# A change to a kernel

A Trainium2 kernel in raw Bass. Each change is traced through the code before it is run; then its result is given, and at the end why.

## The inputs

From the reference program:

~~~python
D_MODEL = 2048
BATCH = 1
SEQ = 256
DEPTH = 2
MIX_WIDTH = D_MODEL
EPS = 1e-6
LRU_WIDTH = MIX_WIDTH // 2
LRU_BLOCKS = 8
LRU_BLOCK_W = LRU_WIDTH // LRU_BLOCKS
CONV_W = 4
LRU_C = 8.0
MLSTM_WIDTH = MIX_WIDTH // 2
MLSTM_HEADS = 4
MLSTM_DV = MLSTM_WIDTH // MLSTM_HEADS
MLSTM_DK = MLSTM_DV // 2
MLSTM_QK = MLSTM_HEADS * MLSTM_DK
MLSTM_CHUNK = 128
AB_IN = 2 * LRU_WIDTH + 2 * MLSTM_QK + 2 * MLSTM_WIDTH + 2 * MLSTM_HEADS
SB_HEADS = 16
SB_HEAD_DIM = MIX_WIDTH // SB_HEADS
SB_BLOCK = 128
FFN_HIDDEN = ((8 * D_MODEL // 3 + 255) // 256) * 256
kernel_name = "hybrid_rglru_mlstm_stickbreaking_adaln"
_drawn_inputs = setup_inputs
def setup_inputs(seed: int = 0) -> dict:
    key = jax.random.key(seed)
    ks = jax.random.split(key, 24)
    f32 = jnp.float32
    ne, no = (DEPTH + 1) // 2, DEPTH // 2
    def nrm(k, shape, scale):
        return jax.random.normal(k, shape, f32) * scale
    u = jax.random.uniform(ks[13], (ne, LRU_WIDTH), f32, 0.9, 0.999)
    mlstm_gate_b = jnp.stack([nrm(ks[14], (ne, MLSTM_HEADS), 0.1),
                              jax.random.uniform(ks[15], (ne, MLSTM_HEADS), f32, 3.0, 6.0)], axis=1)
    return {
        "x": nrm(ks[0], (BATCH, SEQ, D_MODEL), 1.0),
        "c": nrm(ks[1], (BATCH, D_MODEL), 1.0),
        "ada_w": nrm(ks[2], (DEPTH, 2, D_MODEL, 3 * D_MODEL), 0.5 * D_MODEL ** -0.5),
        "ada_b": nrm(ks[3], (DEPTH, 2, 3 * D_MODEL), 0.02),
        "norm_g": 1.0 + nrm(ks[4], (DEPTH, 2, D_MODEL), 0.02),
        "final_g": 1.0 + nrm(ks[5], (D_MODEL,), 0.02),
        "ffn_w1": nrm(ks[6], (DEPTH, D_MODEL, FFN_HIDDEN), D_MODEL ** -0.5),
        "ffn_w3": nrm(ks[7], (DEPTH, D_MODEL, FFN_HIDDEN), D_MODEL ** -0.5),
        "ffn_w2": nrm(ks[8], (DEPTH, FFN_HIDDEN, D_MODEL), FFN_HIDDEN ** -0.5),
        "ab_w_in": nrm(ks[9], (ne, D_MODEL, AB_IN), D_MODEL ** -0.5),
        "ab_w_out": nrm(ks[10], (ne, MIX_WIDTH, D_MODEL), MIX_WIDTH ** -0.5),
        "lru_conv_w": nrm(ks[11], (ne, CONV_W, LRU_WIDTH), CONV_W ** -0.5),
        "lru_conv_b": nrm(ks[12], (ne, LRU_WIDTH), 0.02),
        "lru_gate_w": nrm(ks[16], (ne, 2, LRU_BLOCKS, LRU_BLOCK_W, LRU_BLOCK_W), LRU_BLOCK_W ** -0.5),
        "lru_gate_b": nrm(ks[17], (ne, 2, LRU_WIDTH), 0.02),
        "lru_lambda": jnp.log(u) - jnp.log1p(-u),
        "mlstm_gate_b": mlstm_gate_b,
        "mlstm_norm_g": 1.0 + nrm(ks[18], (ne, MLSTM_WIDTH), 0.02),
        "sb_w_qkv": nrm(ks[19], (no, D_MODEL, 3 * SB_HEADS * SB_HEAD_DIM), D_MODEL ** -0.5),
        "sb_w_out": nrm(ks[20], (no, SB_HEADS * SB_HEAD_DIM, D_MODEL), (SB_HEADS * SB_HEAD_DIM) ** -0.5),
    }
def setup_inputs(seed=0):
    import zlib
    import numpy as np
    out = dict(_drawn_inputs(seed))
    spreads = {}
    factors = {'norm_g': 4.498,
     'final_g': 7.544,
     'lru_conv_b': 8.0,
     'lru_gate_b': 8.0,
     'mlstm_norm_g': 27.36}
    for name, (base, spread) in spreads.items():
        noise = np.random.default_rng([zlib.crc32(name.encode()), seed]).standard_normal(out[name].shape)
        drawn = base * np.exp(spread * noise) if base else spread * noise
        out[name] = __import__('jax').numpy.asarray(drawn.astype(out[name].dtype))
    for name, factor in factors.items():
        out[name] = (out[name] * factor).astype(out[name].dtype)
    return out
~~~

## The kernel

This version passes the check below. Parts that the changes do not touch are left out, as marked.

~~~python
from contextlib import ExitStack
import concourse.bass as bass
from concourse import mybir
ALU = mybir.AluOpType
ACT = mybir.ActivationFunctionType
AX = mybir.AxisListType
F32 = mybir.dt.float32
F32R = mybir.dt.float32r
P = 128
T = 256
D = 2048
KT = D // P
# ... lines 13 to 21 left out
GROUPS = [16, 16, 12]
CH = 4
HALF = D // 2
HK = KT // 2
NEVER = -1e30
STRIPS, STRIP = 4, 32
CREDIT = 4
# ... lines 29 to 32 left out
QUAD = 4
# ... lines 34 to 47 left out
VARIANCE_AT, SPREAD_AT = 6, 10
QUARTER = D // 4
# ... lines 50 to 55 stand in the diff
FULL_PE = {0: [("gate_sums", None)], 1: [("gate_rows", None)], 3: [("head", 0)], 5: [("head", 1)], 7: [("head", 2)], 9: [("head", 3)],
           11: [("head", 4)], 12: [("lru", 0)], 13: [("head_roots", None)], 14: [("lru", 1)],
# ... lines 58 to 74 left out
def run_stream(eng, body, between):
    def bodies(first, count, kind, pair=0, units=0, q=0, i0=0):
        with eng.Fori(0, count) as i:
            body(i + first, kind, q, i + i0, i * (units // 2) + pair, units)
    def ffn(first, layer):
        up, down, gates, values = f"up{layer}", f"down{layer}", f"gates{layer}", f"values{layer}"
# ... lines 81 to 118 left out
        else:
# ... lines 120 to 122 left out
            body(b + UP[2], down + "short", 2, 0, 70, 2, turn=True)
            body(b + UP[2] + 1, down + "short", 2, 1, 71, 2)
            body(b + UP[2] + 2, down + "short", 2, 2, 0, 0)
            body(b + UP[2] + 3, down + "short", 2, 3, 0, 0, last=True)
    between("start", None)
    between("prologue", None)
    for j in range(6):
        body(IN0 + j, FULL[j // 2], 0, j % 2, 0, 0)
    body(OUT0, "out0", 0, 0, 37, 2, True)
    body(OUT0 + 1, "out0", 0, 1, 38, 2)
    body(OUT0 + 2, "out0", 0, 2, 39, 2)
    body(OUT0 + 3, "out0", 0, 3, 40, 0, last=True)
    between("norm", 1)
    ffn(FFN0, 0)
# ... lines 137 to 147 stand in the diff
    body(OUT1, "out1", 0, 0, 85, 2, True)
    bodies(OUT1 + 1, DOWN - 2, "out1", 86, 2, i0=1)
    body(OUT1 + DOWN - 1, "out1", 0, DOWN - 1, 0, 0, last=True)
# ... lines 151 to 154 left out
    return n + (s + 2) // CH, (s + 2) % CH
def units_at(s, units, kind=""):
# ... lines 157 to 164 stand in the diff
def splits_ahead(n, s, kind, units, raw_start):
    if kind in FULL:
# ... lines 167 to 178 left out
def token_down(kind):
    return kind[:5] == "down1"
def is_pair(kind):
    return kind[:5] == "gates" or kind[:6] == "values"
# ... lines 183 to 193 left out
    return fresh and kind in NORM_OF
def raw_start_next(units, last):
    return last and units >= 0
def bass_trunk(nc, xT, c_row, wts, ada, ada_b, norm_g, wgate, conv, lru_w, lru_b, lam, gate_b, mnorm_g, final_g, rows, out):
    with ExitStack() as ctx:
# ... lines 199 to 202 left out
        ps = ctx.enter_context(nc.psum_tensor("ps", [P, 8, 512], F32))
# ... lines 204 to 213 left out
        whigh = sb("whigh", [P, 4, HALF], F32R)
        wlow = sb("wlow", [P, 4, HALF], F32R)
# ... lines 216 to 219 left out
        work = sb("work", [P, 34, T])
# ... lines 221 to 252 left out
        names = """c_loaded c_spread norm_consts_loaded small_loaded lru_w_loaded stored
# ... lines 254 to 264 left out
            masks_ready strips_clear strip_pick_ready gates_summed gate_halves gate_rows forget_abs forget_exp forget_log
            decay_rows rows_written rows_spread rstd_written gate_cols gate_cols_read m_scores_raw m_weights m_masked m_scored m_products m_floor_ready m_den_abs m_normed
# ... lines 267 to 273 stand in the diff
        O, X, Y = (work[:, i:i + 8, :] for i in (8, 16, 24))
        GW, XC = lru_space[:, 0:8, :], lru_space[:, 8:16, :]
        def flat(ap):
            return ap.rearrange("p a t -> p (a t)")
        silu_gates = flat(work[:, 0:4, :]).rearrange("p (j n) -> p j n", j=2)
        hidden_tokens = flat(work[:, 4:8, :]).rearrange("p (j n) -> p j n", j=2)
        blocks_turned = flat(work[:, 8:12, :])
        hidden_landing = work[:, 28:32, :]
        def work_tile(i):
            return flat(work[:, bass.ds(i, 1), :])
        vtok = [flat(work[:, 16 + 4 * j:20 + 4 * j, :]) for j in range(2)]
        m_weight = flat(work[:, 24:27, :])[:, 0:T + P]
        m_score = flat(work[:, 24:27, :])[:, T + P:2 * (T + P)]
# ... lines 287 to 289 left out
            return head2_squares[:, :] if h == 2 else work[:, 30 + h, :]
# ... lines 291 to 296 stand in the diff
            return tuple(work_r[:, i + 3 * w:i + 3 * w + 3, :].rearrange("p a t -> p (a t)").rearrange("p (h n) -> p h n", h=2) for i in (28, 16))
        def s_tmp(w):
            return flat(work[:, 22 + 3 * w:25 + 3 * w, :]).rearrange("p (h n) -> p h n", h=2)
# ... lines 300 to 302 left out
        head_rstd = flat(mid_space[:, HM:HM + 2, :, :].rearrange("p a b t -> p (a b) t")).rearrange("p (h t) -> p h t", h=HM)
# ... lines 304 to 306 left out
        x_tokens = flat(work[:, 12:28, :]).rearrange("p (j n) -> p j n", j=2)
        gate_row = flat(x[:, 0:8, :])
        final_row = flat(x[:, 8:16, :])
        scaled_sum = flat(work[:, 28:32, :]).rearrange("p (j n) -> p j n", j=2)
# ... lines 311 to 364 left out
        def _(sp):
# ... lines 366 to 376 left out
            def full_body(n):
                for s in range(CH):
                    sp.wait_ge(S["halves_multiplied"], n * 8 + 2 * s + 2 + CREDIT)
# ... lines 380 to 386 left out
            def body(n, kind, q, i, pair, units, fresh=False, inner={}, last=False, turn=False, stage=None):
                if kind in FULL:
                    return full_body(n)
                for s in range(CH):
                    if units >= 0:
                        held = place_of(s, starts_raw(kind, fresh))
                        if starts_raw(kind, fresh) and held < 2:
                            sp.wait_ge(S["halves_multiplied"], n * 8 + 2 * held + 2 + CREDIT)
                        else:
                            sp.wait_ge(S["low_ready"], n * 8 + 2 * held + 2)
                        chunk = place_of(s, raw_start_next(units, last)) + CH + KT
                        sp.dma_start(raw[:, s, :], wts[bass.ds(n * CH + chunk, 1), :, :].rearrange("a p n -> p (a n)"))\
                          .then_inc(weight_loaded[s], 16)
                    for u in units_at(s, units, kind):
                        sp.wait_ge(S["unit_done"], pair * 2 + u + 1)
                        sp.dma_start(adaw[:, u % 2, :], ada[bass.ds(pair * 2 + u, 1), :, :].rearrange("a p n -> p (a n)"))\
                          .then_inc(ada_loaded[u % 2], 16)
# ... lines 404 to 437 left out
        def _(pool):
# ... lines 439 to 450 left out
            def squares(norm):
                done = 31 * (norm - 1)
                pool.wait_ge(S["variance_ready"], norm)
                pool.wait_ge(S["chunks_evicted"], LAST_UPDATE[norm] * CH + 1 + CREDIT)
                pool.memset(squares_sum, 0.0).then_inc(S["square_step"], 1)
                def squared(m):
                    xm = x[:, bass.ds(m, 1), :].rearrange("p a t -> p (a t)")
                    pool.wait_ge(S["chunks_evicted"], m + LAST_UPDATE[norm] * CH + 1 + CREDIT)
                    pool.wait_ge(S["square_step"], m * 2 + done + 1)
                    pool.tensor_tensor(square, xm, xm, ALU.mult).then_inc(S["square_step"], 1)
                with pool.Fori(0, KT - 1) as m:
                    squared(m)
                    pool.wait_ge(S["square_step"], m * 2 + done + 2)
                    pool.tensor_tensor(squares_sum, squares_sum, square, ALU.add).then_inc(S["square_step"], 1)
            def between(name, c):
# ... lines 466 to 473 left out
                elif name == "scores":
                    for w in range(2):
                        pool.wait_ge(S["s_softplus"], c * 2 + w + 1)
                        for h in range(2):
                            for block in (slice(0, P), slice(T, T + P)):
                                m = s_soft(w)[:, h, block]
                                pool.affine_select(out=m, in_=m, compare_op=ALU.is_gt, fill=0.0, base=0,
                                                   pattern=[[1, P]], channel_multiplier=-1).then_inc(S["s_masked"], 1)
# ... lines 482 to 489 left out
        def _(act):
# ... lines 491 to 502 left out
            def tokens_tile(norm, m):
                if m >= 12:
                    act.wait_ge(S["chunks_evicted"], LAST_UPDATE[norm] * CH + m + 1 + CREDIT)
                act.activation(tokens[:, m, 0:T], x[:, m, :], ACT.Copy, scale=slope[:, m:m + 1]).then_inc(S["tokens_ready"], 1)
            def full_body(n, kind, i):
                for s in range(CH):
# ... lines 509 to 515 left out
                    act.wait_ge(S["halves_multiplied"], n * 8 + 2 * s + 2 + CREDIT)
                    if kind == "o":
                        act.activation(O[:, m, :], chunk, ACT.Tanh, scale=0.5).then_inc(S["chunks_evicted"], 1)
# ... lines 519 to 526 left out
            def body(n, kind, q, i, pair, units, fresh=False, inner={}, last=False, turn=False, stage=None):
                if kind in FULL:
                    return full_body(n, kind, i)
                for s in range(CH):
                    if last and s == (2 if token_down(kind) else CH - 1):
# ... lines 532 to 534 left out
                    spare = last and token_down(kind)
                    if token_down(kind) and q == 0 and i == 0:
                        rows_stage(s)
                    if turn and s == 0 and not is_pair(kind):
                        tile, count = turned_quad(kind, q, i)
# ... lines 540 to 547 stand in the diff
                        act.activation(mid[:, tile:tile + QUAD, 0, :], hidden_landing, ACT.Copy).then_inc(S["hidden_high"], QUAD)
                    if kind[:5] == "gates" and s == 3:
                        tile, count = quad(kind, q, i)
                        act.wait_ge(S["halves_multiplied"], n * 8 + 8 + CREDIT)
                        act.wait_ge(S["chunks_evicted"], n * CH + CREDIT)
# ... lines 553 to 556 left out
                        act.sem_inc(S["chunks_evicted"], CH)
                    if raw_start_next(units, last):
                        norm = NORM_BEHIND[kind]
                        if s == 0:
                            act.wait_ge(S["slope_ready"], norm + KT)
                            act.wait_ge(S["chunks_evicted"], LAST_UPDATE[norm] * CH + 12 + CREDIT)
                            act.activation(tokens[:, :, T], mod_vec(3 * norm), ACT.Copy).then_inc(S["tokens_ready"], 1)
                        for m in TOKEN_TILES[s][0]:
                            tokens_tile(norm, m)
                    if kind in STORED and not (starts_raw(kind, fresh) and s < 2):
# ... lines 567 to 573 stand in the diff
                        if starts_raw(kind, fresh) and s == 1:
                            act.activation(work[:, 2, :], work[:, 0, :], ACT.Silu, bias=raw_col[:, 0:1]).then_inc(S["silu_ready"], 1)
                        else:
# ... lines 577 to 582 stand in the diff
                        for m in TOKEN_TILES[s][1]:
                            tokens_tile(norm, m)
                    for stage_ in inner.get(s, ()):
                        between(*stage_)
            def norm(i):
                act.wait_ge(S["chunks_evicted"], LAST_UPDATE[i] * CH + KT + CREDIT)
                act.activation(last_square, x[:, KT - 1, :], ACT.Square).then_inc(S["last_squared"], 1)
                act.wait_ge(S["variance_ready"], i + 1)
                act.activation(rstd[:, :], ps[:, 7, 0:2], ACT.Sqrt, scale=1.0 / D, bias=epsb[:, 0:1]).then_inc(S["std_ready"], 1)
                tokens_tile(i, KT - 1)
                for k in range(KT):
# ... lines 594 to 599 stand in the diff
                    act.wait_ge(S["hidden_ready"], turned_quad(kind, q, i)[1])
                for a, b in [(a, b) for a in range(4) for b in range(4)][first:behind]:
                    src = blocks_turned[32 * a:32 * a + 32, :].rearrange("f (j m c) -> f m j c", j=2, m=QUAD)[:, :, :, 32 * b:32 * b + 32]
                    dst = hidden_landing[32 * b:32 * b + 32, :, :].rearrange("f m (j t) -> f m j t", t=P)[:, :, :, 32 * a:32 * a + 32]
                    act.activation(dst, src, ACT.Copy).then_inc(S["blocks_moved"], 1)
# ... lines 605 to 613 left out
            def last_tokens():
                for j in range(2):
# ... lines 616 to 620 left out
                    for first, width in OUT_PARTS[:2]:
                        part = x_tokens[:, j, first:first + width]
                        act.activation(part, part, ACT.Copy, scale=rstd[:, j:j + 1]).then_inc(S["final_ready"], 1)
            def between(name, c):
                if name == "start":
                    act.sem_inc(S["high_ready"], OUT0 * 8)
# ... lines 627 to 630 left out
                elif name == "prologue":
# ... lines 632 to 640 left out
                    act.activation(tri_r[:, :], tri[:, :], ACT.Copy).then_inc(S["masks_ready"], 1)
                    act.activation(minus_r[:, :], minus[:, :], ACT.Copy).then_inc(S["masks_ready"], 1)
                    act.activation(ident_r[:, :], ident[:, :], ACT.Copy).then_inc(S["masks_ready"], 1)
                    act.activation(shut_r[:, :], shut[:, :], ACT.Copy).then_inc(S["masks_ready"], 1)
                    act.wait_ge(S["variance_ready"], 1)
                    act.activation(rstd_full, ps[:, 7, 0:T], ACT.Sqrt, scale=1.0 / D, bias=epsb[:, 0:1]).then_inc(S["std_ready"], 1)
                    for dst, src in ((wg[:, :, :], wgate), (convw[:, :, :], conv), (lrub[:, :, :], lru_b), (lamb[:, :], lam),
                                     (gb[:, :], gate_b), (mng[:, :], mnorm_g)):
                        act.dma_start(dst, src).then_inc(S["small_loaded"], 16)
# ... lines 650 to 653 left out
                    for b in range(4):
                        act.wait_ge(S["qk_summed"], b + 1)
                        act.activation(flat(work[:, 2 * b:2 * b + 2, :]), ps[:, b, :], ACT.Copy).then_inc(S["chunks_evicted"], 1)
                elif name == "gate_sums":
                    act.wait_ge(S["gates_summed"], 1)
                    act.wait_ge(S["strips_clear"], 1)
                    for j in range(STRIPS):
                        rows_j = slice(j * STRIP, j * STRIP + 2 * HM)
                        act.activation(gate_sum[rows_j, :], ps[rows_j, 4, 0:T], ACT.Copy).then_inc(S["gate_halves"], 1)
                elif name == "gate_rows":
                    act.dma_start(flat(GW), lru_w).then_inc(S["lru_w_loaded"], 16)
                    act.wait_ge(S["lam_abs"], 1)
                    act.activation(lamt[:, 1, :], lamt[:, 0, :], ACT.Exp, scale=-1.0).then_inc(S["lam_exp"], 1)
                    act.wait_ge(S["forget_abs"], 1)
                    act.activation(row(2), row(1), ACT.Exp, scale=-1.0).then_inc(S["forget_exp"], 1)
# ... lines 669 to 708 left out
                elif name == "mlstm_low":
                    for j in range(0, 8, 4):
                        act.wait_ge(S["m_out"], j + 4)
                        act.activation(mid[:, j:j + 4, 0, :], O[:, j:j + 4, :], ACT.Copy).then_inc(S["m_high"], 1)
                elif name == "lru":
                    act.wait_ge(S["lam_ready"], 1)
                    for n in (2 * c, 2 * c + 1):
# ... lines 716 to 718 left out
                        act.activation(r, r, ACT.Tanh, scale=0.5, bias=lrub[:, 0, n:n + 1]).then_inc(S["lru_tanh"], 1)
# ... lines 720 to 736 left out
                elif name == "scores":
# ... lines 738 to 743 left out
                    for w in range(2):
                        act.wait_ge(S["s_exp1"], c * 2 + w + 1)
                        act.activation(s_tmp(w), s_tmp(w), ACT.Ln, bias=ones[:, 0:1]).then_inc(S["s_log"], 1)
                elif name == "soft_parts":
                    for w in range(2):
                        act.wait_ge(S["s_masked"], (c * 2 + w) * 4 + 4)
                        act.activation(s_parts(w)[0], s_soft(w), ACT.Copy).then_inc(S["s_soft_high"], 1)
                elif name in ("sums", "last_sums"):
                    for w in range(2):
                        act.wait_ge(S["s_logits"], c * 2 + w + 1)
                        act.activation(s_tmp(w), ps[:, 4 + 2 * w:6 + 2 * w, 0:T + P], ACT.Exp).then_inc(S["s_probs"], 1)
                elif name in ("values", "last_values"):
                    for w in range(2):
                        act.wait_ge(S["s_out"], c * 2 + w + 1)
                        act.activation(mid[:, bass.ds(c * 4 + 2 * w, 2), 0, :],
                                       ps[:, 4 + 2 * w, :].rearrange("p (h t) -> p h t", h=2), ACT.Copy).then_inc(S["s_high"], 1)
            run_stream(act, body, between)
        @block.vector
        def _(dve):
# ... lines 763 to 772 left out
            def add_unit(place, u, first):
                if u == 0 and first is not None:
                    dve.wait_ge(S["mod_added"], first)
                dve.tensor_tensor_reduce(out=place, in0=place, in1=cact[:, :], scale=1.0, scalar=0.0, op0=ALU.mult,
                                         op1=ALU.add, accum_out=dots[:, u:u + 1]).then_inc(S["unit_done"], 1)
            def add_to_mod(first, units):
                dve.wait_ge(S["unit_done"], first + units + 2)
                columns = mod[:, bass.ds(first, units)]
                dve.tensor_tensor(columns, columns, dots[:, 0:units], ALU.add).then_inc(S["mod_added"], units)
# ... lines 782 to 787 left out
            def sum_halves(dst, s):
                dve.tensor_reduce(dst, halves_sum(s), AX.X, ALU.add).then_inc(S["chunks_evicted"], 1)
            def update_x(n, s, kind, q, i):
# ... lines 791 to 797 left out
                dve.scalar_tensor_tensor(tmp, ps[:, s, 0:T], gate, xm, ALU.mult, ALU.add).then_inc(S["half_added"], 1)
                dve.wait_ge(S["half_added"], count + 1)
                dve.scalar_tensor_tensor(xm, ps[:, s, T:2 * T], gate, tmp, ALU.mult, ALU.add).then_inc(S["chunks_evicted"], 1)
# ... lines 801 to 819 left out
            def body(n, kind, q, i, pair, units, fresh=False, inner={}, last=False, turn=False, stage=None):
                if kind in FULL:
                    return full_body(n, kind)
                for s in range(CH):
# ... lines 824 to 838 left out
                    if not is_pair(kind) and not token_down(kind):
                        dve.wait_ge(S["halves_multiplied"], n * 8 + 2 * s + 2 + CREDIT)
                    if kind[:6] == "values" and s == 3:
                        tile, count = quad(kind, q, i)
                        dve.wait_ge(S["halves_multiplied"], n * 8 + 8 + CREDIT)
# ... lines 844 to 848 left out
                        dve.wait_ge(S["chunks_evicted"], n * CH + CREDIT)
                        dve.sem_inc(S["chunks_evicted"], CH)
                    elif is_pair(kind) or last and token_down(kind):
                        pass
                    elif token_down(kind):
                        if s < 2:
                            dve.wait_ge(S["chunks_evicted"], n * CH + s + CREDIT)
                            dve.sem_inc(S["chunks_evicted"], 1)
                        elif s == 3 and not (q == 2 and i == 2):
                            token_update(n, q, i)
                    elif kind in STORED:
                        first, tiles, number, numbers, factor = STORED[kind]
                        dst = work_tile(i * tiles + (first + s))
                        if raw_start and s < 2:
                            rescaled(NORM_OF[kind], dst, s)
                            dve.wait_ge(S["raw_scaled"], 2 * (NORM_OF[kind] - 1) + s + 1)
# ... lines 865 to 879 stand in the diff
                            if raw_start and s == 0:
                                rescaled(NORM_OF[kind], work[:, 0, :], 0)
                                dve.wait_ge(S["raw_scaled"], 2 * (NORM_OF[kind] - 1) + 1)
                                dve.sem_inc(S["chunks_evicted"], 1)
                            else:
                                sum_halves(work[:, j, :], s)
                        else:
# ... lines 887 to 889 left out
                            if raw_start and s == 1:
                                rescaled(NORM_OF[kind], work[:, 4, :], 1)
                                dve.wait_ge(S["raw_scaled"], 2 * (NORM_OF[kind] - 1) + 2)
                                dve.sem_inc(S["chunks_evicted"], 1)
# ... lines 894 to 896 left out
                            else:
                                sum_halves(work[:, 4 + j, :], s)
                                dve.wait_ge(S["silu_ready"], count + 1)
                                dve.wait_ge(S["chunks_evicted"], n * CH + s + 1 + CREDIT)
# ... lines 901 to 912 left out
                    if kind[:6] == "values" and s == 3 and i < PAIRS[q] - 1:
# ... lines 914 to 916 left out
                        dve.transpose(blocks_turned, flat(work[:, 4:8, :])).then_inc(S["blocks_ready"], 1)
# ... lines 918 to 937 left out
            def x_stage(first):
                for a, b in [(a, b) for a in range(4) for b in range(4)][first:first + 2]:
                    src = x[32 * a:32 * a + 32, :, :].rearrange("p k (j t) -> p k j t", j=2)[:, :, :, 32 * b:32 * b + 32]
                    dst = x_tokens[32 * b:32 * b + 32, :, :].rearrange("p j (k f) -> p k j f", f=P)[:, :, :, 32 * a:32 * a + 32]
                    dve.transpose(dst, src).then_inc(S["x_turned"], 1)
            def token_bank(i):
                return i % 2 * 2
            def scale_tokens(i, j):
                def blocks(ap):
                    return ap.rearrange("t (m p) -> t m p", p=P)
                gates = gate_row.rearrange("t (p m) -> t m p", m=KT)[:, 4 * i:4 * i + 4, :]
                dve.tensor_tensor(blocks(scaled_sum[:, j, :]), blocks(ps[:, token_bank(i) + j, :]), gates, ALU.mult)\
                   .then_inc(S["token_scaled"], 1)
            def add_tokens(q, i, j):
                dve.wait_ge(S["token_scaled"], 2 * (q * DOWN + i) + j + 1)
                part = x_tokens[:, j, quarter(i)]
                dve.tensor_tensor(part, part, scaled_sum[:, j, :], ALU.add).then_inc(S["token_added"], 1)
            def token_update(n, q, i):
                dve.wait_ge(S["gate_spread"], 16)
                dve.wait_ge(S["x_turned"], 4 * 4)
                dve.wait_ge(S["halves_multiplied"], n * 8 + 8 + CREDIT)
# ... lines 959 to 961 left out
                dve.sem_inc(S["chunks_evicted"], 2)
# ... lines 963 to 978 left out
            def last_tokens():
                for j in range(2):
# ... lines 981 to 985 left out
                    dve.tensor_reduce(rstd[:, j:j + 1], square_sums[:, j, :], AX.X, ALU.add).then_inc(S["last_summed"], 1)
# ... lines 987 to 1047 left out
            def between(name, c):
# ... lines 1049 to 1185 left out
                elif name == "lru_out":
                    dve.wait_ge(S["chunks_evicted"], (IN0 + 4) * CH + c + 1 + CREDIT)
# ... lines 1188 to 1193 left out
                elif name == "scores":
                    for w in range(2):
                        z = ps[:, 4 + 2 * w:6 + 2 * w, 0:T + P]
                        dve.wait_ge(S["s_log"], c * 2 + w + 1)
                        dve.scalar_tensor_tensor(s_soft(w), z, 0.0, s_tmp(w), ALU.max, ALU.add).then_inc(S["s_softplus"], 1)
                elif name == "soft_parts":
                    for w in range(2):
                        high, low = s_parts(w)
                        dve.wait_ge(S["s_soft_high"], c * 2 + w + 1)
                        dve.tensor_tensor(low, s_soft(w), high.bitcast(F32), ALU.subtract).then_inc(S["s_soft_low"], 1)
# ... lines 1204 to 1211 left out
        def _(pe):
            def fresh_half(n, kind):
                src = mid if kind[:3] == "out" else hn
                pe.wait_ge(S["chunks_evicted"], n * CH + 2)
                pe.wait_ge(S["low_ready"], n * 8 + 3)
                for kk in range(KT):
                    if kk == HK:
                        pe.wait_ge(S["low_ready"], n * 8 + 4)
                    if kind == "out0":
                        if kk == 0:
                            pe.wait_ge(S["lru_in"], LT)
                        pe.wait_ge(S["mixer_low"], kk // 4 + 1 if kk < 8 else kk - 8 + 3)
                    elif kind == "out1":
# ... lines 1225 to 1228 left out
                        pe.wait_ge(S["s_low"], kk // 2 + 1 + 2)
                    w = slice(kk % HK * P, kk % HK * P + P)
                    for s in range(2):
                        half = 2 * s + kk // HK
# ... lines 1233 to 1272 left out
            def token_products(src, kk, j, bank_, half, k, final, spare=False):
                tok = slice(j * P, j * P + P)
                high, low = split_place(half, HALF, spare)
                w = slice(k * 512, k * 512 + 512)
                for first, a, b in ((kk == 0, 0, high), (False, 0, low), (False, 1, high)):
                    ins = pe.matmul(ps[:, bank_, :], src[:, kk, a, tok], b[:, w], start=first, stop=kk == final and a == 1,
                                    skip_group_check=True)
                return ins
            def tokens_body(n, kind, q, i, turn, inner, last, stage):
# ... lines 1282 to 1299 stand in the diff
                                ins = token_products(mid if down else hn, kk, j, first_bank + j, (2 * s + h) % 4, k, 3 * CH - 1 if short else KT - 1)
                        ins.then_inc(S["halves_multiplied"], 1)
                        if turn and s == 0 and h == 0 and down:
                            turn_quad(kind, q, i)
                    for stage_ in inner.get(s, ()):
# ... lines 1305 to 1314 left out
            def start_tile(k):
# ... lines 1316 to 1328 left out
                        ins.then_inc(S["v_summed"], 1)
# ... lines 1330 to 1336 stand in the diff
                if starts_raw(kind, fresh):
                    raw_pair(n, kind)
                elif fresh:
                    fresh_half(n, kind)
                src = mid if kind[:3] in ("out", "dow") else hn
                kts = GROUPS[2] if "short" in kind else KT
                turn_behind = kts - QUAD - 5
                for s in range(2 if fresh else 0, CH):
# ... lines 1345 to 1351 stand in the diff
                        awaits_tokens = starts_raw(kind, fresh) and s == 2
                        for k in range(min(HK, kts - h * HK)):
                            kk = h * HK + k
                            if awaits_tokens:
                                pe.wait_ge(S["hn_ready"], KT * (NORM_OF[kind] - 1) + kk + 1)
                            if kind[:4] == "down":
                                if kk >= kts - 4 or kk % 4 == 0:
                                    first = q * GROUPS[0] + int(kind[4]) * FT
# ... lines 1360 to 1371 stand in the diff
                        ins.then_inc(S["halves_multiplied"], 1)
                    for stage_ in inner.get(s, ()):
                        between(*stage_)
# ... lines 1375 to 1391 left out
            def between(name, c):
                if name == "start":
                    pe.sem_inc(S["halves_multiplied"], CREDIT)
# ... lines 1395 to 1425 left out
                elif name == "head":
# ... lines 1427 to 1429 left out
                    if c == 0:
# ... lines 1431 to 1435 left out
                        pe.wait_ge(S["chunks_evicted"], CREDIT)
# ... lines 1437 to 1463 left out
                elif name == "lru":
                    pe.wait_ge(S["lru_w_loaded"], 16)
                    gw = flat(GW).rearrange("p (g n e) -> p g n e", g=2, n=LT)
# ... lines 1467 to 1470 left out
                    for n in (2 * c, 2 * c + 1):
                        pe.wait_ge(S["conv_ready"], n + 1)
                        for g, gate in enumerate(lru_gates(n)):
                            ins = pe.matmul(gate, gw[:, g, n, :], XC[:, n, :], start=True, stop=True)
                        ins.then_inc(S["lru_gates_ready"], 1)
# ... lines 1476 to 1481 stand in the diff
                            pe.matmul(ps[:, 4 + h, 0:T], k[:, 0:P], q, start=True, stop=False, skip_group_check=True)
                            ins = pe.matmul(ps[:, 4 + h, T:T + P], k[:, P:T], q[:, P:T], start=False, stop=False,
                                            skip_group_check=True)
                        ins.then_inc(S["s_scores"], 1)
                elif name == "sums":
                    for w in range(2):
                        pe.wait_ge(S["s_soft_low"], c * 2 + w + 1)
# ... lines 1489 to 1496 left out
                        ins.then_inc(S["s_logits"], 1)
                elif name == "values":
                    pe.wait_ge(S["chunks_evicted"], (c * 3 + (IN1 + 3)) * CH + CREDIT)
                    for w in range(2):
                        pe.wait_ge(S["s_probs"], c * 2 + w + 1)
                        for h in range(2):
                            dst = ps[:, 4 + 2 * w, h * T:h * T + T]
# ... lines 1504 to 1510 left out
def kernel(x, c, ada_w, ada_b, norm_g, final_g, ffn_w1, ffn_w3, ffn_w2, ab_w_in, ab_w_out, lru_conv_w, lru_conv_b,
# ... lines 1512 to 1515 left out
    def chunks(w):
# ... lines 1517 to 1525 left out
    def token_chunks(w):
# ... lines 1527 to 1531 left out
    def put_ffn(layer):
        first = 0
        for n in GROUPS:
# ... lines 1535 to 1537 left out
            put(np.stack([chunks(w1[layer][:, lead]), chunks(w3[layer][:, lead])], axis=1).reshape(2 * plain, P, D))
            for m in range(first + plain, first + n, 4):
                for w in (w1, w3):
                    put(token_chunks(w[layer][:, m * P:m * P + 512]))
            put(chunks(w2[layer][cols]) if layer == 0 else token_downs(w2[layer][cols]))
            first += n
    put(w_in[:, 2048:4096].reshape(KT, P, D))
    put(chunks(w_in[:, 4096:5120]))
    put(chunks(w_in[:, :2048]))
    w_out = np.asarray(ab_w_out)[0]
    put(chunks(np.concatenate([w_out[1024:], w_out[:1024]])))
# ... lines 1549 to 1555 stand in the diff
    def cols(a, lead):
        a = np.asarray(a).reshape(lead, -1, P)
# ... lines 1558 to 1585 left out
~~~

## The check

Each version is built for the chip and then run in the instruction-level simulator with its race detector on. The run must end, and the outputs must be finite and agree with the reference within bounds. A version can fail by a data race, a semaphore race, a deadlock, NaN or inf, wrong values, a read of memory that it has not written, or a refusal by the build. The simulator fills memory that was never written with NaN and refuses most reads of bytes that still belong to an earlier tile.

## Change 1, to the kernel above

~~~diff
--- before.py
+++ after.py
@@ -50,6 +50,7 @@
 OUT_PARTS = [(0, 768), (768, 768), (3 * QUARTER, QUARTER)]
 X_TURN = {("gates", 0): 0, ("gates", 2): 2, ("values", 1): 4}
 UPDATES = {"out0": 0, "down0": KT, "out1": KT * 4}
+ATTENTION = ("vs", "qtok", "ktok")
 STORED = {"q": (0, 0, 0, 8, float(DH) ** -0.5), "k": (4, 0, 4, 8, 1.0)}
 FULL = ("o", "x_branch", "y_branch")
 FULL_UNITS = (2, 2, 2, 2, 2, 3, 1, 2, 1, 2, 2, 2, 1, 1, 1, 1, 1, 2, 2, 2, 2, 2, 2, 2)
@@ -137,11 +138,11 @@
     between("norm", 2)
     body(IN1, "q", 0, 0, 72, 2, True)
     body(IN1 + 1, "k", 0, 0, 73, 4)
-    with eng.Fori(0, 3) as g:
+    for g in range(3):
         b = g * 3 + (IN1 + 2)
         body(b, "vs", 0, g, g * 3 + 75, 2, inner={1: [("scores", g)]})
-        body(b + 1, "q", 0, g + 1, g * 3 + 76, 2, inner={0: [("soft_parts", g)], 1: [("sums", g)]})
-        body(b + 2, "k", 0, g + 1, g * 3 + 77, 2, inner={1: [("values", g)]})
+        body(b + 1, "qtok", 0, g + 1, g * 3 + 76, 2, inner={0: [("soft_parts", g)], 1: [("sums", g)]})
+        body(b + 2, "ktok", 0, g + 1, g * 3 + 77, 2, inner={1: [("values", g)]})
     body(IN1 + 11, "vs", 0, 3, 84, 2, inner={1: [("scores", 3)], 3: [("soft_parts", 3)]})
     between("last_sums", 3)
     between("last_values", 3)
@@ -157,8 +158,10 @@
     if kind[:6] == "values":
         return [s // 2] if units and s % 2 == 0 else []
     return range(s * units // CH, (s + 1) * units // CH)
-def bank(kind, s):
-    return (s + 2) % CH if kind == "k" else s
+def attention_bank(kind, g):
+    return 2 * ((g + (kind == "qtok")) % 2)
+def turned_before_scores(g):
+    return 2 * 16 * g
 def full_units(slot):
     first = EARLY + sum(FULL_UNITS[:slot])
     return range(first, first + FULL_UNITS[slot])
@@ -267,7 +270,7 @@
             m_squared m_square_summed m_meansq m_roots m_rstd_rows m_rstd_spread m_gated m_out m_high
             conv_tap conv_ready lru_gates_ready lru_tanh lru_decay lru_a_ready lru_in_gated lru_root_in
             lru_roots lru_in lru_state lru_out lru_high mixer_low
-                        s_scores s_abs s_exp1 s_log s_softplus s_masked s_soft_high s_soft_low s_logits s_probs
+                        s_turned s_scores s_abs s_exp1 s_log s_softplus s_masked s_soft_high s_soft_low s_logits s_probs
             s_out s_high s_low dve_chain pool_chain""".split()
         S = {n: sem(n) for n in names}
         x_loaded = [sem(f"x_loaded{q}") for q in range(4)]
@@ -291,6 +294,7 @@
         def lru_gates(n):
             return ps[:, 6 + n % 2, 0:T], ps[:, 6 + n % 2, T:2 * T]
         s_vtok = flat(work[:, 12:16, :]).rearrange("p (j n) -> p j n", j=2)
+        s_blocks = flat(work[:, 8:12, :]).rearrange("p (j n) -> p j n", j=2)
         def s_soft(w):
             return flat(work[:, 16 + 3 * w:19 + 3 * w, :]).rearrange("p (h n) -> p h n", h=2)
         def s_parts(w):
@@ -540,8 +544,12 @@
                         for b in range(2):
                             act.wait_ge(S["hidden_turned"], turned_before(kind, q) + 2 * b + 2)
                             act.activation(mid[:, bass.ds(tile + 2 * b, 2), 0, :], turned_tiles(b), ACT.Copy).then_inc(S["hidden_high"], 2)
+                    if kind == "vs" and i and s == 0:
+                        turn_heads("k", n - 1, i, 0)
                     if ahead:
                         split(*chunk, 0, spare=spare)
+                    if kind == "vs" and i and s == 0:
+                        turn_heads("k", n - 1, i, 8)
                     if kind[:6] == "values" and i and s == 0:
                         tile, count = turned_quad(kind, q, i)
                         act.wait_ge(S["blocks_moved"], 16 * quads_sent(kind, q, i))
@@ -567,7 +575,7 @@
                         first, tiles, number, numbers, factor = STORED[kind]
                         act.wait_ge(S["halves_multiplied"], n * 8 + 2 * s + 2 + CREDIT)
                         dst = work_tile(i * tiles + (first + s))
-                        act.activation(dst, ps[:, bank(kind, s), T:2 * T], ACT.Copy, scale=factor)\
+                        act.activation(dst, ps[:, s, T:2 * T], ACT.Copy, scale=factor)\
                            .then_inc(S["half_stored"], 1)
                     if kind[:2] == "up" and s % 2:
                         act.wait_ge(S["chunks_evicted"], n * CH + s + CREDIT)
@@ -577,6 +585,8 @@
                             act.activation(work[:, 2 + s // 2, :], work[:, s // 2, :], ACT.Silu).then_inc(S["silu_ready"], 1)
                     if ahead:
                         split(*chunk, 1, second_width(kind, s, i), spare)
+                    if kind == "ktok" and s in (0, 2):
+                        turn_heads("q", n - 1, i, 4 * s)
                     if kind[:5] == "gates" and i and s in MOVES:
                         move_blocks(kind, q, i, *MOVES[s])
                     if raw_start_next(units, last):
@@ -594,6 +604,13 @@
                     act.wait_ge(S["scaled_ready"], 4 * (i - 1) + k // 4 + 1)
                     act.activation(hn[:, k, 0, :], normed(k // 4)[:, k % 4, :], ACT.Identity, bias=mod_vec(3 * i)[:, k:k + 1])\
                        .then_inc(S["hn_high_ready"], 1)
+            def turn_heads(which, n, g, first):
+                first_tile, tiles, number, numbers, factor = STORED[which]
+                act.wait_ge(S["chunks_evicted"], n * CH + CH + CREDIT)
+                for a, b in [(a, b) for a in range(4) for b in range(4)][first:first + 8]:
+                    src = s_blocks[32 * a:32 * a + 32, :, :].rearrange("f j (m c) -> f m j c", c=P)[:, :, :, 32 * b:32 * b + 32]
+                    dst = work[32 * b:32 * b + 32, first_tile:first_tile + 4, :].rearrange("f m (j t) -> f m j t", t=P)[:, :, :, 32 * a:32 * a + 32]
+                    act.activation(dst, src, ACT.Copy, scale=factor).then_inc(S["s_turned"], 1)
             def move_blocks(kind, q, i, first, behind):
                 if first == 0:
                     act.wait_ge(S["blocks_ready"], quads_sent(kind, q, i))
@@ -865,15 +882,24 @@
                             dve.tensor_scalar(dst, dst, raw_col[:, s:s + 1], factor, ALU.add, ALU.mult).then_inc(S["chunks_evicted"], 1)
                         else:
                             dve.wait_ge(S["half_stored"], i * numbers + (number + s + 1) - 2)
-                            dve.scalar_tensor_tensor(dst, ps[:, bank(kind, s), 0:T], factor, dst, ALU.mult, ALU.add)\
+                            dve.scalar_tensor_tensor(dst, ps[:, s, 0:T], factor, dst, ALU.mult, ALU.add)\
                                .then_inc(S["chunks_evicted"], 1)
+                    elif kind in ("qtok", "ktok"):
+                        if s < 2:
+                            dve.wait_ge(S["chunks_evicted"], n * CH + s + CREDIT)
+                            dve.sem_inc(S["chunks_evicted"], 1)
+                        elif s == 3:
+                            if i > 1 or kind == "ktok":
+                                dve.wait_ge(S["s_turned"], turned_before_scores(i - 1) + (16 if kind == "ktok" else 0))
+                            for j in range(2):
+                                dve.transpose(s_blocks[:, j, :], ps[:, attention_bank(kind, i) + j, :]).then_inc(S["chunks_evicted"], 1)
                     elif kind == "vs":
                         if s < 2:
                             dve.wait_ge(S["chunks_evicted"], n * CH + s + CREDIT)
                             dve.sem_inc(S["chunks_evicted"], 1)
                         elif s == 3:
                             for j in range(2):
-                                dve.tensor_copy(s_vtok[:, j, :], ps[:, 2 + j, :]).then_inc(S["chunks_evicted"], 1)
+                                dve.tensor_copy(s_vtok[:, j, :], ps[:, attention_bank(kind, i) + j, :]).then_inc(S["chunks_evicted"], 1)
                     elif kind[:2] == "up":
                         j = s // 2
                         if s % 2 == 0:
@@ -1282,18 +1308,18 @@
                 if last:
                     return last_tokens_body(n, q, i)
                 down, short = token_down(kind), "short" in kind
-                first_bank = i % 2 * 2 if down else 0 if kind[:5] == "gates" else 2
+                first_bank = attention_bank(kind, i) if kind in ATTENTION else i % 2 * 2 if down else 0 if kind[:5] == "gates" else 2
                 for s in range(CH):
                     for h in range(2):
                         pe.wait_ge(S["low_ready"], n * 8 + 2 * s + h + 1)
-                        if s == 0 and h == 0 and kind != "vs":
+                        if s == 0 and h == 0 and not (kind == "vs" and i == 0):
                             pe.wait_ge(S["chunks_evicted"], n * CH + (2 if kind[:5] == "gates" and not turn else 0))
                         for k in range(2 - h if short else 2):
                             kk = 3 * s + 2 * h + k if short else 4 * s + 2 * h + k
                             if down and i == 0:
                                 pe.wait_ge(S["hidden_ready"], q * GROUPS[0] + FT + kk + 1)
                         for j in range(2):
-                            if s == 0 and h == 0 and kind == "vs":
+                            if s == 0 and h == 0 and kind == "vs" and i == 0:
                                 pe.wait_ge(S["chunks_evicted"], n * CH + 1 + j)
                             for k in range(2 - h if short else 2):
                                 kk = 3 * s + 2 * h + k if short else 4 * s + 2 * h + k
@@ -1330,7 +1356,7 @@
                 if k < KT - 1:
                     ins.then_inc(S["start_done"], 1)
             def body(n, kind, q, i, pair, units, fresh=False, inner={}, last=False, turn=False, stage=None):
-                if kind == "vs" or is_pair(kind) or token_down(kind):
+                if kind in ATTENTION or is_pair(kind) or token_down(kind):
                     return tokens_body(n, kind, q, i, turn, inner, last, stage)
                 if kind in FULL:
                     return full_body(n)
@@ -1345,7 +1371,7 @@
                     if turn:
                         pe.wait_ge(S["chunks_evicted"], n * CH + (CH if s >= 2 else 0))
                     else:
-                        pe.wait_ge(S["chunks_evicted"], n * CH + (min(s + 3, CH) if kind == "k" else s + 1))
+                        pe.wait_ge(S["chunks_evicted"], n * CH + s + 1)
                     for h in range(2):
                         pe.wait_ge(S["low_ready"], n * 8 + 2 * s + h + 1)
                         half = (2 * s + h) % 4
@@ -1360,12 +1386,12 @@
                                     pe.wait_ge(S["hidden_ready"], first + (kk + 1 if kk >= kts - 4 else kk + 4))
                             w = slice(k * P, k * P + P)
                             if k % 2:
-                                pe.matmul(ps[:, bank(kind, s), T:2 * T], wlow[:, half, w], src[:, kk, 0, :], start=False, stop=False,
+                                pe.matmul(ps[:, s, T:2 * T], wlow[:, half, w], src[:, kk, 0, :], start=False, stop=False,
                                           skip_group_check=True)
-                            ins = pe.matmul(ps[:, bank(kind, s), :], whigh[:, half, w], src[:, kk, :, :], start=kk == 0, stop=kk == kts - 1,
+                            ins = pe.matmul(ps[:, s, :], whigh[:, half, w], src[:, kk, :, :], start=kk == 0, stop=kk == kts - 1,
                                             skip_group_check=True)
                             if k % 2 == 0:
-                                pe.matmul(ps[:, bank(kind, s), T:2 * T], wlow[:, half, w], src[:, kk, 0, :], start=False, stop=False,
+                                pe.matmul(ps[:, s, T:2 * T], wlow[:, half, w], src[:, kk, 0, :], start=False, stop=False,
                                           skip_group_check=True)
                             if turn and s == 0 and kk == turn_behind:
                                 turn_quad(kind, q, i)
@@ -1476,6 +1502,8 @@
                 elif name == "scores":
                     pe.wait_ge(S["chunks_evicted"], (c * 3 + (IN1 + 2)) * CH + CREDIT)
                     pe.wait_ge(S["s_low"], c * 2 + 2)
+                    if c:
+                        pe.wait_ge(S["s_turned"], turned_before_scores(c))
                     for w in range(2):
                         for h in (2 * w, 2 * w + 1):
                             q, k = work[:, h, :], work[:, 4 + h, :]
@@ -1549,7 +1577,7 @@
     put_ffn(0)
     qkv = np.asarray(sb_w_qkv)[0]
     for g in range(4):
-        for j, layout in enumerate((chunks, chunks, token_chunks)):
+        for j, layout in enumerate((token_chunks if g else chunks, token_chunks if g else chunks, token_chunks)):
             put(layout(qkv[:, j * D + g * 512:j * D + g * 512 + 512]))
     put(chunks(np.asarray(sb_w_out)[0]))
     put_ffn(1)
~~~

### Trace

1. Hunks in order.
   - New tuple ATTENTION.
   - run_stream: the Fori over g becomes a Python loop, and the later q and k bodies become "qtok" and "ktok".
   - `bank` goes. `attention_bank` (PSUM pair 0-1 or 2-3) and `turned_before_scores` (32g) arrive.
   - New semaphore s_turned, and new view s_blocks on work 8:12.
   - ACT: turn_heads is called in "vs" (i>0, s=0, for k) and in "ktok" (s=0 and 2, for q). The STORED copy reads bank s.
   - DVE: a "qtok"/"ktok" branch transposes PSUM into s_blocks. "vs" copies from attention_bank.
   - PE: first_bank, the waits, and the route into tokens_body change. Plain bodies use bank s. "scores" waits on s_turned.
   - Host: token_chunks for the q and k of g>0.

2. Meaning of the counts. CREDIT is 4, and `act.wait_ge(S["chunks_evicted"], n * CH + CREDIT)` means that every body before n is evicted. So n*CH alone means every body up to n-2 is evicted, and n*CH+s+1 means chunk s of body n-1 is evicted as well. On halves_multiplied, n*8+8+CREDIT means that all of body n is multiplied.

3. First q and k (bodies IN1, IN1+1). k used banks 2,3,0,1 and now uses 0,1,2,3. Its wait changed from min(s+3,CH) to s+1, which is chunk s of q, and that chunk held bank s. The ACT copy and the DVE sum also read bank s. These agree.

4. vs at i=0: attention_bank("vs",0) = 2*(0%2) = 0, so banks 0 and 1. PE waits n*CH+1+j before column j, which is k's chunk j evicted from bank j. Closed by `pe.wait_ge(S["chunks_evicted"], n * CH + 1 + j)`.

5. Banks by hand from `2 * ((g + (kind == "qtok")) % 2)`, where g is the body's i:
   - vs0: 0
   - qtok1: (1+1)%2 → 0
   - ktok1: 1%2 → 2
   - vs1: 2
   - qtok2: 3%2 → 2
   - ktok2: 0
   - vs2: 0
   - qtok3: 0
   - ktok3: 2
   - vs3: 2

   Neighbours alternate only from qtok to ktok. vs0→qtok1, ktok1→vs1, vs1→qtok2, ktok2→vs2, vs2→qtok3 and ktok3→vs3 stay on one pair. The question is whether the PE wait covers a repeat.

6. PE at qtok1, n = IN1+3. The condition `not (kind == "vs" and i == 0)` holds, so the wait is `n * CH + 0`. By step 2 that is every body up to IN1+1 (k), so vs0 is not covered. Numerically it needs (IN1+3)*4. After vs0's two early increments of 1 the count may already be (IN1+2)*4+4+2 = (IN1+3)*4+2, before either s=3 copy has run.

7. DVE at vs0, s=3: it waits for halves_multiplied of n*8+8+CREDIT, that is, until PE has finished vs0. Then it runs `dve.tensor_copy(s_vtok[:, j, :], ps[:, attention_bank(kind, i) + j, :])` from banks 0 and 1. The increment that lets DVE begin reading comes from the last matmul in front of qtok1 on PE. qtok1's first matmul, with start set at kk=0, writes bank 0.

8. Could low_ready hold PE back until after the copies? PE needs low_ready n*8+1 for qtok1. The look-ahead `n + (s + 2) // CH, (s + 2) % CH` places that chunk's split at s=2 of vs0, before DVE's s=3. The lines that write the low part are left out, but chunk 0 belongs to step s=2, so its split does not follow the copies. The inner stage ("soft_parts", at s=0) comes after s=0's matmuls. "scores" in vs0 waits only for the bodies before vs0. No printed line orders the copies before the overwrite.

9. What the overlap does. The Trainium skill (PSUM) states that a TensorE write and a VectorE read of one bank and quadrant at the same time raise a collision, and that the hardware does not arbitrate. The copies read 512 columns on 128 partitions, which is all four quadrants of banks 0 and 1. Even without overlap in one cycle, the read and the overwrite have no order between them.

10. Second place, ktok1→vs1. At s=3 DVE first waits for s_turned >= 0+16 and then transposes banks 2 and 3. Those 16 come from ACT's turns in ktok at s=0 and s=2. vs1 on PE, n = IN1+5, waits only n*CH+0, which is up to qtok1, and starts writing bank 2. The gap is wider here, because the transposes may be held back by ACT. Six neighbours carry the fault in all.

11. qtok→ktok for comparison: qtok1 is on 0 and ktok1 on 2, last used by k's chunks 2 and 3. ktok1 waits for every body up to vs0, which includes k. That hand-over is sound, and the n*CH wait is right only when neighbours alternate like this.

12. s_turned counts. Each turn_heads call makes 8 increments and each tile set takes two calls, so q gives 16 and k gives 16, 32 per g. DVE qtok2 waits 32, which is k1 turned in vs1 at s=0. ktok2 waits 32+16. PE scores c waits 32c. ACT's turns wait for evictions of body n-1, which do not need later ACT work: qtok2's transposes need only vs1's turns. No cycle appears.

13. Is work 0:8 overwritten while scores(0) reads it? ACT's q turn in ktok1 waits until qtok1 is evicted. That follows qtok1's matmuls, which come after scores(0) on PE, and matmuls complete in program order. Closed by turn_heads' `n * CH + CH + CREDIT`.

14. Legality. The new DVE transposes read 4-byte PSUM with one PSUM input, [128,512] in 32x32 blocks, into SBUF. The ACT copies carry a partition dimension and three free ones. The last body, vs3, is on banks 2 and 3, while out1's early half uses 0 and 1, freed by qtok3. Nothing here is refused on the printed rules.

15. Weighing. The layout and the turns look consistent, but the bank formula gives equal pairs to neighbouring bodies under a wait that frees only the body before last. The first meeting is qtok1's matmul into bank 0 against vs0's tensor_copy, and it is unordered on every schedule. The race detector should stop there, ahead of any wrong value.

Verdict before the run: it fails with a data race (chance of passing: 4 in 100).

### Result

The version failed with a data race.

~~~text
PsumBankConflict: PSUM bank conflict (core 0): DVE READ(ps) and the earlier PE WRITE(ps) both use PSUM bank 0, partitions 0-31, and nothing orders them: the earlier instruction is PE instruction #5127 and engine DVE is only synchronized with PE instructions through #5109.
Prior Instruction I-13733 :  PE Matmult out=[dt.float32@ps_set:[[4096, 128], [1, 512]]] in=[dt.float32r@whigh_set+1536:[[4096, 128], [1, 512]], dt.float32r@hn_set+1792:[[8192, 128], [1, 128]]] start_tensor_calc=False stop_tensor_calc=False tile_size=(128, 128) tile_position=(0, 0) 
Current Instruction I-6595 : DVE TensorCopy wait:S[halves_multiplied]>=380 out=[dt.float32@work_set+3072:[[8704, 128], [1, 512]]] in=[dt.float32@ps_set:[[4096, 128], [1, 512]]]  update:S[chunks_evicted]++1
~~~

## Trying a fix

Steps 5 to 7 found this. The DVE copy into `work_set+3072` (work tile 12, `s_vtok`) waits for 380 = 46*8+8+4 and reads bank 0. PE's #5127 already writes `qtok`'s fourth kk tile there. `attention_bank` shifts the wrong kind, `"qtok"`; shifting `"ktok"` makes all neighbours alternate.

~~~diff
--- before.py
+++ after.py
@@ -160,5 +160,5 @@
     return range(s * units // CH, (s + 1) * units // CH)
 def attention_bank(kind, g):
-    return 2 * ((g + (kind == "qtok")) % 2)
+    return 2 * ((g + (kind == "ktok")) % 2)
 def turned_before_scores(g):
     return 2 * 16 * g
~~~

From vs0 the pairs now start at banks 0, 2, 0, 2 and so on, ending with ktok3 on 0 and vs3 on 2. The n*CH wait therefore frees each reused pair. For qtok1 it covers k's chunks in banks 2 and 3, and out1's early half follows ktok3's eviction. No count changes. The remaining risk is a fault that the race hid, in the head turns, the reuse of work 8:12 or a left-out line that depends on the kind. Chance of passing: 85 in 100.

The patched version passed the check.

The run confirms that the formula was the fault and that no further fault hid behind it in the simulator; the patched version was not run on a chip. The patch cures: it adds no wait and gives up no part of the change. PE's `first_bank` and both DVE reads call `attention_bank`, so no second printed place needs mending. The head turns passed only together with the rest.

## Why change 1 failed

The rule that decides is the code's own: `n * CH + 0` proves only the bodies up to n-2 evicted, so a bank pair may be reused two bodies later but not by the next body. vs0 keeps its own gate on k.

Before the change, vs used banks 2 and 3, and the next q waited `n * CH + s + 1` per bank.

On hardware (not run) the fault would remain: the PSUM page says that a TensorE write and a VectorE read of one bank and quadrant at once are not arbitrated and raise an error. With no order, qtok1 can also overwrite sums that DVE has not yet read.

The trace in hindsight. Steps 5 to 7 decided it, and recounted, the ten pairs, the six repeated neighbours and the counts (IN1+3)*4 and (IN1+3)*4+2 stand. Step 8 rested partly on left-out low_ready lines; the message settles it, since it finds no order between the copy and the write. Step 10's ktok1→vs1 has the same formula fault; the patched version puts them on pairs 0 and 2, so it is gone there. The pass also agrees with steps 12 and 13: no deadlock or overwrite in the simulator.

To carry over. When PSUM bank pairs are rotated by a formula over loop index and kind, list the pair of every consecutive body, and compare each reuse distance with how many bodies back the producer's semaphore wait actually reaches.
